# A change to a kernel

A Trainium2 kernel in Tile. Each change is traced through the code before it is run; then its result is given, and at the end why.

## The inputs

From the reference program:

~~~python
D_MODEL = 1024
BATCH = 1
SEQ = 1024
DEPTH = 1
DEC_BATCH = 1
DEC_SEQ = 512
PAST_LEN = 128
D_RNN = D_MODEL
RG_BLOCKS = 16
RG_BW = D_RNN // RG_BLOCKS
RG_C = 8.0
CONV_W = 4
CONV_LEFT = 2
HEAD_DIM = 64
HEADS_PER_GROUP = 8
ATT_GROUPS = ((128, 1), (512, 4), (2048, 16))
N_GROUPS = len(ATT_GROUPS)
ATT_W = N_GROUPS * HEADS_PER_GROUP * HEAD_DIM
ATT_OUT = HEADS_PER_GROUP * HEAD_DIM
ATT_BLOCK = 64
ROT_DIM = HEAD_DIM // 4
ROPE_THETA = 500000.0
D_FF = ((-(-8 * D_MODEL // 3) + 255) // 256) * 256
N_MOD = 6
EPS = 1e-6
NEG_INF = -1e30
IN_SPLITS = (D_RNN, 2 * D_RNN, 2 * D_RNN + ATT_W, 2 * D_RNN + 2 * ATT_W, 2 * D_RNN + 3 * ATT_W)
IN_COLS = 2 * D_RNN + 3 * ATT_W + 2 * D_MODEL
kernel_name = 'griffin_dilated_window_adaln_encoder'
_drawn_inputs = setup_inputs
def setup_inputs(seed: int = 0) -> dict:
    key = jax.random.key(seed)
    ks = jax.random.split(key, 24)
    def nrm(k, shape, s):
        return jax.random.normal(k, shape, jnp.float32) * s
    a0 = jax.random.uniform(ks[15], (DEPTH, 2, D_RNN), jnp.float32, minval=0.9, maxval=0.999)
    return {
        'x_prompt': nrm(ks[0], (BATCH, SEQ, D_MODEL), 1.0),
        'x_sample': nrm(ks[1], (DEC_BATCH, DEC_SEQ, D_MODEL), 1.0),
        'c_prompt': nrm(ks[2], (BATCH, D_MODEL), 1.0),
        'c_sample': nrm(ks[3], (DEC_BATCH, D_MODEL), 1.0),
        'w_ada': nrm(ks[4], (DEPTH, D_MODEL, N_MOD * D_MODEL), 0.5 * D_MODEL ** -0.5),
        'b_ada': nrm(ks[5], (DEPTH, N_MOD * D_MODEL), 0.01),
        'norm1_g': 1.0 + nrm(ks[6], (DEPTH, D_MODEL), 0.02),
        'w_in': nrm(ks[7], (DEPTH, D_MODEL, IN_COLS), D_MODEL ** -0.5),
        'conv_w': nrm(ks[8], (DEPTH, CONV_W, D_RNN), CONV_W ** -0.5),
        'conv_b': nrm(ks[9], (DEPTH, D_RNN), 0.01),
        'rg_wa': nrm(ks[10], (DEPTH, 2, RG_BLOCKS, RG_BW, RG_BW), RG_BW ** -0.5),
        'rg_ba': nrm(ks[11], (DEPTH, 2, RG_BLOCKS, RG_BW), 0.01),
        'rg_wx': nrm(ks[12], (DEPTH, 2, RG_BLOCKS, RG_BW, RG_BW), RG_BW ** -0.5),
        'rg_bx': nrm(ks[13], (DEPTH, 2, RG_BLOCKS, RG_BW), 0.01),
        'rg_lambda': jnp.log(a0) - jnp.log1p(-a0),
        'w_br_rnn': nrm(ks[16], (DEPTH, D_RNN, D_MODEL), D_RNN ** -0.5),
        'w_br_attn': nrm(ks[17], (DEPTH, ATT_OUT, D_MODEL), ATT_OUT ** -0.5),
        'w_out': nrm(ks[18], (DEPTH, D_MODEL, D_MODEL), D_MODEL ** -0.5),
        'norm2_g': 1.0 + nrm(ks[19], (DEPTH, D_MODEL), 0.02),
        'w_ffn_in': nrm(ks[20], (DEPTH, D_MODEL, 2 * D_FF), D_MODEL ** -0.5),
        'w_ffn_out': nrm(ks[21], (DEPTH, D_FF, D_MODEL), D_FF ** -0.5),
        'final_g': 1.0 + nrm(ks[22], (D_MODEL,), 0.02),
    }
def setup_inputs(seed=0):
    import zlib
    import numpy as np
    out = dict(_drawn_inputs(seed))
    spreads = {}
    factors = {'b_ada': 4.696,
     'norm1_g': 8.0,
     'conv_b': 8.0,
     'rg_ba': 41.61,
     'rg_bx': 37.085,
     'norm2_g': 8.0,
     'final_g': 8.057}
    for name, (base, spread) in spreads.items():
        noise = np.random.default_rng([zlib.crc32(name.encode()), seed]).standard_normal(out[name].shape)
        drawn = base * np.exp(spread * noise) if base else spread * noise
        out[name] = __import__('jax').numpy.asarray(drawn.astype(out[name].dtype))
    for name, factor in factors.items():
        out[name] = (out[name] * factor).astype(out[name].dtype)
    return out
~~~

## The kernel

This version passes the check below. Parts that the changes do not touch are left out, as marked.

~~~python
from collections import deque
from contextlib import ExitStack
import numpy as np
import concourse.bass as bass
import concourse.tile as tile
from concourse import mybir
from concourse._compat import with_exitstack
F32 = mybir.dt.float32
F32R = mybir.dt.float32r
BF16 = mybir.dt.bfloat16
AF = mybir.ActivationFunctionType
ALU = mybir.AluOpType
PSUM = bass.MemoryType.PSUM
P = 128
D = 1024
KD = 8
SEQS = ((0, 1024), (1024, 512))
T = 1536
NCH = 3
CH = 512
NT = 12
NFF = 22
# ... lines 23 to 30 stand in the diff
    blocks, tiles = [], []
    if g == 2:
        for i in range(NT):
            blocks.append((P * i, P))
            tiles.append((P * i, P, 256 if i < 8 else 384, [(i, 0, P)]))
        return blocks, tiles
    for base, n in SEQS:
        L = n // d
        for r in range(d):
            b = base + r * L
            if L == P:
                blocks.append((b, P))
                tiles.append((b, P, 64, [(len(blocks) - 1, 0, P)]))
# ... lines 44 to 46 left out
            for a, e in zip(edges[:-1], edges[1:]):
                blocks.append((b + a, e - a))
            for i in range(L // P):
                lo, hi = max(0, P * i - 64), min(L, P * i + 192)
                use = []
                for m in (first + i, first + i + 1):
                    o, w = blocks[m]
                    use.append((m, o - b - lo, w))
                tiles.append((b + lo, hi - lo, 64 if i == 0 else 0, use))
    return blocks, tiles
@with_exitstack
def encoder_kernel(
    ctx: ExitStack, tc: tile.TileContext,
    x, cT, c, w_ada1, w_ada2, b_ada1, vecs, final_g, w_in, w_bra, w_brb, w_out, w_fi, w_fo, gw,
    rope, mask, ident, y_prompt, y_sample, dbg=None, manual=True,
):
    nc = tc.nc
    v, s, g_, pe, sp = nc.vector, nc.scalar, nc.gpsimd, nc.tensor, nc.sync
    def dram(name, shape):
# ... lines 66 to 72 stand in the diff
    x1d = dram("x1d", [T, D])
    ffd = dram("ffd", [NFF, P, T])
    gtd = dram("gtd", [2, 2, D])
    if manual:
        ctx.enter_context(tc.manual_schedule())
    const = ctx.enter_context(tc.tile_pool(name="const", bufs=1))
    act1 = ctx.enter_context(tc.tile_pool(name="act1", bufs=6))
    wts = ctx.enter_context(tc.tile_pool(name="wts", bufs=2))
    tmp = ctx.enter_context(tc.tile_pool(name="tmp", bufs=2))
    psm = ctx.enter_context(tc.tile_pool(name="psm", bufs=4, space=PSUM))
    pss = ctx.enter_context(tc.tile_pool(name="pss", bufs=4, space=PSUM))
    def mmb():
        return psm.tile([P, CH], F32, tag="mm", name="mm")
    def sdb():
        return pss.tile([P, CH], F32, tag="sd", name="sd")
    idt = const.tile([P, P], F32, name="idt")
    vec = const.tile([P, 144], F32, name="vec")
    AB = const.tile([P, 4, 2, KD], F32, name="AB")
    mod = const.tile([P, 4, 2, KD], F32, name="mod")
    st = const.tile([P, 64], F32, name="st")
    side = deque()
    debt = [0.0]
    def drive(gen, rate=1.0):
        for _ in gen:
            debt[0] += rate
            while debt[0] >= 1.0:
                debt[0] -= 1.0
                if side:
                    side.popleft()()
    def drain():
        while side:
            side.popleft()()
    class Stream:
        def __init__(self, srcs, pool=wts, shape=(P, KD, P), raw="raw", hi="hi", lo="lo", rb=None):
            self.srcs, self.pool, self.shape = srcs, pool, list(shape)
            self.tags, self.rb = (raw, hi, lo), rb
            self.raws, self.parts = {}, {}
            self.nl = self.ns = 0
        def load(self, n):
            while self.nl < min(n, len(self.srcs)):
                t = self.pool.tile(self.shape, F32, tag=self.tags[0], bufs=self.rb, name="wraw")
                sp.dma_start(out=t, in_=self.srcs[self.nl])
# ... lines 115 to 120 stand in the diff
                lo = self.pool.tile(self.shape, F32R, tag=self.tags[2], name="wlo")
                split(t, hi, lo)
                self.parts[self.ns] = (hi, lo)
                self.ns += 1
        def get(self, i):
            self.load(i + 1)
            self.split(i + 1)
            return self.parts.pop(i)
        def ahead(self, i):
            self.load(i + 2)
            self.split(i + 2)
            self.load(i + 3)
    def split(t, hi, lo):
        s.copy(out=hi, in_=t)
        v.tensor_tensor(out=lo, in0=t, in1=hi.bitcast(F32), op=ALU.subtract)
    def mm3(ps, w, xs, nk, k0=0, first=True, last=True):
        hi, lo = w
        xh, xl = xs
        for k in range(k0, nk):
            a = first and k == 0
            z = last and k == nk - 1
# ... lines 142 to 149 left out
        v.reciprocal(out=dst, in_=b)
# ... lines 151 to 154 left out
    sp.dma_start(out=vec, in_=vecs)
    sp.dma_start(out=idt, in_=ident)
# ... lines 157 to 168 left out
    zs = Stream([w_in[i].rearrange("p (k m) -> p k m", k=KD) for i in zorder])
    p0s = ctx.enter_context(ExitStack())
    p0 = p0s.enter_context(tc.tile_pool(name="p0", bufs=1))
# ... lines 172 to 175 left out
    sp.dma_start(out=ct, in_=cT)
    sp.dma_start(out=cb, in_=c.partition_broadcast(P))
# ... lines 178 to 182 left out
        sp.dma_start(out=a, in_=x[t * P:(t + 1) * P, :])
# ... lines 184 to 223 left out
    def h_tiles():
        h.append(tuple(act1.tile([P, KD, CH], F32R, tag="a", name=nm) for nm in ("hh", "hl")))
    def h_tr(cc, k):
        ps = sdb()
# ... lines 228 to 230 left out
    def h_ev(cc, k, ps):
        hh, hl = h[cc]
        q = 0 if cc < 2 else 1
        tt = p0.tile([P, CH], F32, tag="ht", bufs=3, name="ht")
# ... lines 235 to 239 left out
    sp.dma_start(out=b1, in_=b_ada1)
# ... lines 241 to 272 left out
    def zgroup(w, cc, xs=None, nk=KD):
        hh, hl = xs if xs is not None else h[cc]
        hi, lo = w
        ps = mmb()
        W = (lambda k: hi[:, k], lambda k: lo[:, k])
        X = (lambda k: hh[:, k], lambda k: hl[:, k])
        half = nk // 2
        mm3(ps, W, X, half, last=False)
        yield None
        mm3(ps, W, X, nk, k0=half, first=False)
        yield ps
    zi = [0]
# ... lines 285 to 288 left out
        for cc in range(NCH):
# ... lines 290 to 308 left out
        for cc in range(1, NCH):
# ... lines 310 to 318 left out
    def mg_evac(i):
        def f(ps, cc):
            t = tmp.tile([P, CH], F32, tag="t2", name="gs")
            s.activation(out=t, in_=ps, func=AF.Sigmoid)
            g_.dma_start(out=gated[i, :, cc * CH:(cc + 1) * CH], in_=t)
        return f
# ... lines 325 to 331 left out
    with ExitStack() as sc:
        pr = sc.enter_context(tc.tile_pool(name="pr", bufs=1))
# ... lines 334 to 342 left out
        v.reciprocal(out=tb, in_=tb)
# ... lines 344 to 358 left out
            def f(ps, cc):
                o = 2 + cc * CH if cc < 2 else 1028
                s.copy(out=xp[:, o:o + CH], in_=ps)
            return f
        def gr_evac(gg):
            def f(ps, cc):
                s.copy(out=gg[:, cc * CH:(cc + 1) * CH], in_=ps)
# ... lines 366 to 369 left out
        for i in range(1):
            gparts.append([pr.tile([P, 4, P], F32R, name=f"g{nm}{i}") for nm in ("hi", "lo")])
# ... lines 372 to 381 left out
        def rnn_side(j, xp, gwp):
# ... lines 383 to 397 left out
            def gate(cc, dd):
                def f():
                    hi, lo = gwp
                    cols = slice(cc * CH, (cc + 1) * CH)
                    for a, nm in enumerate((f"r{dd}", f"i{dd}")):
                        q = 2 * dd + a
                        ps = sdb()
                        pe.matmul(ps, lhsT=hi[:, q], rhs=R["xh"][:, cols], start=True, stop=False)
                        pe.matmul(ps, lhsT=hi[:, q], rhs=R["xl"][:, cols], start=False, stop=False)
                        pe.matmul(ps, lhsT=lo[:, q], rhs=R["xh"][:, cols], start=False, stop=True)
                        s.activation(out=R[nm][:, cols], in_=ps, func=AF.Sigmoid,
                                     bias=vec[:, 56 + 8 * q + j:57 + 8 * q + j])
                return f
            def decay(dd):
                def f():
                    r, i = R[f"r{dd}"], R[f"i{dd}"]
                    a0 = R[f"a{dd}"] = big("a0")
                    s.activation(out=a0, in_=r, func=AF.Exp, scale=kk[:, 1, dd, j:j + 1])
                    s.activation(out=r, in_=r, func=AF.Tanh, scale=kk[:, 2, dd, j:j + 1])
                    g_.tensor_tensor(out=i, in0=i, in1=R["xc"], op=ALU.mult)
                    v.scalar_tensor_tensor(out=r, in0=a0, scalar=1.0, in1=r, op0=ALU.add, op1=ALU.mult)
                    v.tensor_scalar(out=a0, in0=r, scalar1=-1.0, scalar2=1.0, op0=ALU.mult, op1=ALU.add)
                    v.scalar_tensor_tensor(out=r, in0=a0, scalar=1.0, in1=r, op0=ALU.add, op1=ALU.mult)
# ... lines 421 to 425 left out
                def f():
                    r, i, a0 = R[f"r{dd}"], R[f"i{dd}"], R[f"a{dd}"]
                    v.tensor_tensor(out=i, in0=i, in1=r, op=ALU.mult)
                    for b0, n in SEQS:
                        a_, u_, o_ = a0[:, b0:b0 + n], i[:, b0:b0 + n], r[:, b0:b0 + n]
                        if dd:
                            a_, u_, o_ = a_[:, ::-1], u_[:, ::-1], o_[:, ::-1]
                        v.tensor_tensor_scan(out=o_, data0=a_, data1=u_, initial=0.0, op0=ALU.mult, op1=ALU.add)
# ... lines 434 to 473 left out
        drain()
    with ExitStack() as sc:
        pa = sc.enter_context(tc.tile_pool(name="pa", bufs=2))
        rp = pa.tile([P, 2, T], F32, name="rp", bufs=1)
        mk = pa.tile([P, 512], F32, name="mk", bufs=1)
        sp.dma_start(out=rp, in_=rope)
        sp.dma_start(out=mk, in_=mask)
        def fold(dst, cc, d):
            if cc < 2:
                n = CH // d
                return dst[:, 0:1024].rearrange("p (r l) -> p l r", r=d)[:, cc * n:(cc + 1) * n, :]
            return dst[:, 1024:T].rearrange("p (r l) -> p l r", r=d)
        def unf(t, d):
            return t.rearrange("p (l r) -> p l r", r=d)
        def rope_evac(dst, d, scale):
            def f(ps, cc):
                t1 = pa.tile([P, CH], F32, tag="t1", name="t1")
                sh = pa.tile([P, CH], F32, tag="sh", name="sh")
                cols = slice(cc * CH, (cc + 1) * CH)
                v.scalar_tensor_tensor(out=t1, in0=ps, scalar=scale, in1=rp[:, 0, cols], op0=ALU.mult, op1=ALU.mult)
                v.stream_shuffle(sh, ps, SHUF)
                v.scalar_tensor_tensor(out=sh, in0=sh, scalar=scale, in1=rp[:, 1, cols], op0=ALU.mult, op1=ALU.mult)
                v.tensor_tensor(out=fold(dst, cc, d), in0=unf(t1, d), in1=unf(sh, d), op=ALU.add)
            return f
        def v_evac(dst, d):
# ... lines 499 to 505 stand in the diff
            nfull = sum(1 for b in blocks if b[1] == P)
            pos = {b: n for n, b in enumerate(order)}
            vt = pa.tile([P, 16, P], F32, tag="vt", name="vt")
            def vts(lo, hi):
                def f():
                    ps = sdb()
                    n0 = order[lo]
                    w = blocks[n0][1]
                    for n in range(lo, hi):
                        o, w = blocks[order[n]]
                        pe.transpose(ps[:w, (n - lo) * P:(n - lo + 1) * P], vf[:, o:o + w], idt)
                    s.copy(out=vt[:w, lo:hi, :], in_=ps[:w, :(hi - lo) * P].rearrange("p (n m) -> p n m", m=P))
                return f
            slots = []
            for a, b in ((0, nfull), (nfull, len(order))):
                for lo in range(a, b, 4):
                    slots.append([vts(lo, min(lo + 4, b))])
            S = {}
            def stA(i):
                def f():
# ... lines 526 to 532 stand in the diff
                    for e in range(2):
                        r = slice(64 * e, 64 * e + 64)
                        pe.matmul(ps[e][:, :n], lhsT=qf[r, P * i:P * i + P], rhs=kf[r, ks:ks + n],
                                  start=True, stop=True)
# ... lines 537 to 546 stand in the diff
                def f():
                    use = tiles[i][3]
                    sm, ot = S[i]
                    ps = sdb().rearrange("p (b e m) -> p b e m", b=2, e=2)
                    pt = pa.tile([P, 2, 2, P], F32, tag="pt", name="pt")
                    for b, (m, o, w) in enumerate(use):
                        for e in range(2):
                            pe.transpose(ps[:w, b, e, :], sm[:, e, o:o + w], idt)
                    if len(use) == 2 and use[0][2] == use[1][2]:
                        v.tensor_copy(out=pt, in_=ps)
                    else:
                        for b, (m, o, w) in enumerate(use):
                            v.tensor_copy(out=pt[:w, b], in_=ps[:w, b])
                    S[i] = pt, ot
                return f
            def stC(i):
                def f():
                    use = tiles[i][3]
                    pt, ot = S.pop(i)
                    tt = i % 4
                    if tt == 0:
                        S["o"] = sdb()
                    ps = S["o"]
                    for e in range(2):
                        for b, (m, o, w) in enumerate(use):
                            pe.matmul(ps[:, tt * P + 64 * e:tt * P + 64 * e + 64], lhsT=pt[:w, b, e, :],
# ... lines 573 to 581 stand in the diff
                fs = []
                if 0 <= i - 2:
                    fs.append(stC(i - 2))
                if 0 <= i - 1 < NT:
                    fs.append(stB(i - 1))
                if i < NT:
                    fs.append(stA(i))
                slots.append(fs)
# ... lines 590 to 595 stand in the diff
                vf = pa.tile([P, T], F32, tag="vf", bufs=1, name="vf")
# ... lines 597 to 603 stand in the diff
    a2 = ctx.enter_context(ExitStack())
    act2 = a2.enter_context(tc.tile_pool(name="act2", bufs=4))
    def big2(nm, shape, dt=F32R):
        return act2.tile(shape, dt, tag="b", name=nm)
    att = []
    rnn = []
    def ada_slots(sl, first, last):
        def start():
            sp.dma_start(out=sl[:, 0:2, :], in_=c.partition_broadcast(P))
            s.activation(out=sl[:, 0:2, :], in_=sl[:, 0:2, :], func=AF.Silu)
            load(8 * first)
            load(8 * first + 1)
        def load(n):
            sp.dma_start(out=sl[:, 2 + n % 2, :], in_=w_ada2[8 + n])
        def ttr(n, q):
            def f():
                jk = tmp.tile([P, D], BF16, tag="t2", name="jk")
                v.tensor_tensor_reduce(out=jk, in0=sl[:, 2 + n % 2, :], in1=sl[:, q, :], scale=1.0, scalar=0.0,
                                       op0=ALU.mult, op1=ALU.add, accum_out=mod[:, n // 8, q, n % 8:n % 8 + 1])
                if q and n + 2 < 8 * last:
                    load(n + 2)
            return f
        def bias():
            bb = vec[:, 112:144].rearrange("p (a k) -> p a k", k=KD)
            for q in range(2):
                v.tensor_tensor(out=mod[:, first:last, q], in0=mod[:, first:last, q], in1=bb[:, first:last], op=ALU.add)
        return [start] + [ttr(n, q) for n in range(8 * first, 8 * last) for q in range(2)] + [bias]
    def gate_rows(i, m):
        ps = sdb()
        pe.transpose(ps[:16, :P], mod[:, m].rearrange("p a k -> p (a k)"), idt)
        gt = tmp.tile([16, P], F32, tag="t2", name="gt")
        s.copy(out=gt, in_=ps[:16, :P])
        g_.dma_start(out=gtd[i].rearrange("q (k p) -> (q k) p", p=P), in_=gt)
    def ada_second():
        def done():
            g2 = vec[:, 8:16].unsqueeze(1).to_broadcast([P, 2, KD])
            v.scalar_tensor_tensor(out=AB[:, 2], in0=mod[:, 2], scalar=1.0, in1=g2, op0=ALU.add, op1=ALU.mult)
            v.tensor_copy(out=AB[:, 3], in_=mod[:, 1])
# ... lines 642 to 689 stand in the diff
                cc = t // 4
                if t % 4 == 0:
                    att.append(big2("att", [P, 2, 4, CH]))
                ps = sdb()
                for j in range(4):
                    pe.transpose(ps[:, j * P:(j + 1) * P], a[:, j, :], idt)
                cols = slice((t % 4) * P, (t % 4 + 1) * P)
                ps3 = ps.rearrange("p (j m) -> p j m", j=4)
# ... lines 698 to 705 stand in the diff
                        tr(i - 2)
                    if i < NT:
                        work(i)
                        if i + 2 < NT:
                            load(i + 2)
                side.append(f)
# ... lines 712 to 717 stand in the diff
            rnn.append((rh, rl))
            def f(k):
                a = wts.tile([P, 2, CH], F32, tag="raw", name="rraw")
                sp.dma_start(out=a, in_=rnnd[k:k + 2, :, cc * CH:(cc + 1) * CH].rearrange("k p n -> p k n"))
# ... lines 722 to 741 stand in the diff
        glist = [(j + e, cc) for j in range(0, KD, 2) for cc in range(NCH) for e in range(2)]
        def gload(n):
            if n < KD * NCH:
                j, cc = glist[n]
# ... lines 746 to 756 stand in the diff
                if ps is not None:
                    v.tensor_tensor(out=gr, in0=ps, in1=gr, op=ALU.mult)
                yield
            for ps in zgroup(wb, cc, (att[cc][:, 0], att[cc][:, 1]), 4):
                if ps is not None:
                    v.tensor_tensor(out=ga, in0=ps, in1=ga, op=ALU.mult)
                    t = tmp.tile([P, CH], F32, tag="t2", name="mo")
# ... lines 764 to 784 stand in the diff
            ww = {}
            for n, (j, cc) in enumerate(glist):
                if cc == 0:
                    ww[j] = was.get(j), wbs.get(j)
                if n == len(glist) - 3:
                    while side:
                        side.popleft()()
                if cc == 2 and j % 2 == 0:
                    was.load(j + 4)
                    wbs.load(j + 3)
                yield from mgroup(*ww[j], j, cc)
                gload(n + 2)
                if cc == 2:
                    was.split(j + 3)
# ... lines 799 to 804 stand in the diff
        drive(merge(), 0.7)
# ... lines 806 to 812 stand in the diff
        gt1 = {}
        def wo_tile(t):
            q = 0 if t < 8 else 1
            if q not in gt1:
                gt1[q] = pw.tile([P, D], F32, tag="gt", name="gt1")
                sp.dma_start(out=gt1[q], in_=gtd[0, q:q + 1, :].partition_broadcast(P).rearrange("p a d -> p (a d)"))
            xin = pw.tile([P, D], F32, tag="xin", bufs=2, name="xin")
            sp.dma_start(out=xin, in_=x[t * P:(t + 1) * P, :])
            mh, ml = ms.get(t)
            pp = [mmb(), mmb()]
            for k in range(KD):
                wh, wl_ = wo[k // 4]
                kk_ = k % 4
                for (lt, w) in ((mh, wh), (mh, wl_), (ml, wh)):
                    for e in range(2):
                        pe.matmul(pp[e], lhsT=lt[:, k], rhs=w[:, kk_, e * CH:(e + 1) * CH],
                                  start=(k == 0 and lt is mh and w is wh), stop=(k == KD - 1 and lt is ml))
                if k == 1:
                    ms.ahead(t)
                if k == KD - 1:
# ... lines 833 to 841 left out
            xs = pw.tile([P, D], F32, tag="xs", name="xs")
            rstd(st[:, 48:49], st[:, 2 * t:2 * t + 1], 1)
            v.tensor_scalar(out=xs, in0=xin, scalar1=st[:, 48:49], scalar2=None, op0=ALU.mult)
            def f():
                cc = t // 4
                if t % 4 == 0:
                    h2tiles(cc)
                cols = slice((t % 4) * P, (t % 4 + 1) * P)
                for b in range(2):
                    ps = sdb()
                    tt = tmp.tile([P, 4, P], F32, tag="t2", name="tt")
                    for n in range(4):
                        k = 4 * b + n
                        pe.transpose(ps[:, n * P:(n + 1) * P], xs[:, k * P:(k + 1) * P], idt)
                    for n in range(4):
                        k = 4 * b + n
                        s.activation(out=tt[:, n], in_=ps[:, n * P:(n + 1) * P], func=AF.Identity,
                                     scale=AB[:, 2, q, k:k + 1], bias=AB[:, 3, q, k:k + 1])
                    hi = h2[cc][0][:, 4 * b:4 * b + 4, cols]
                    v.tensor_copy(out=hi, in_=tt)
                    v.tensor_tensor(out=h2[cc][1][:, 4 * b:4 * b + 4, cols], in0=tt, in1=hi.bitcast(F32),
                                    op=ALU.subtract)
# ... lines 864 to 876 left out
    with ExitStack() as sc:
        pf = sc.enter_context(tc.tile_pool(name="pf", bufs=1))
        sg = {}
        def fg_evac(ps, cc):
            sg[cc] = pf.tile([P, CH], F32, tag="sg", bufs=4, name="sg")
# ... lines 882 to 891 left out
        def ffn_in():
# ... lines 893 to 896 left out
            for i in range(2, 2 * NFF):
# ... lines 898 to 902 left out
                if i == 2:
                    while side:
                        side.popleft()()
                    side.extend(ada_slots(act1.tile([P, 4, D], F32, tag="a", name="ada"), 3, 4))
                    side.append(lambda: gate_rows(1, 3))
                if i == 2 * NFF - 3:
                    fos.load(2)
                    fos.split(1)
                if i == 2 * NFF - 2:
                    ffs.load(2)
            ffs.split(1)
        drive(ffn_in(), 0.7)
    a2.close()
    with ExitStack() as sc:
        po = sc.enter_context(tc.tile_pool(name="po", bufs=1))
        fgb = po.tile([P, D], F32, name="fgb")
        sp.dma_start(out=fgb, in_=final_g.partition_broadcast(P))
        gt2 = {}
        n = 0
        for cc in range(NCH):
            q = 0 if cc < 2 else 1
            if q not in gt2:
# ... lines 925 to 932 stand in the diff
                fh, fl = ffs.get(n)
                wh, wl_ = fos.get(n)
                for t in range(4):
                    for k2 in range(2):
                        k = 2 * kp + k2
                        cols = slice(t * P, (t + 1) * P)
                        for (lt, w) in ((fh, wh), (fh, wl_), (fl, wh)):
                            for e in range(2):
                                pe.matmul(pp[t][e], lhsT=lt[:, k2, cols], rhs=w[:, k2, e * CH:(e + 1) * CH],
                                          start=(k == 0 and lt is fh and w is wh), stop=(k == NFF - 1 and lt is fl))
                    if t == 0:
# ... lines 944 to 955 stand in the diff
                    cols = slice(e * CH, (e + 1) * CH)
                    v.tensor_tensor(out=a[:, cols], in0=a[:, cols], in1=xs[t][:, cols], op=ALU.add)
                    s.activation(out=xs[t][:, cols], in_=a[:, cols], func=AF.Square,
                                 accum_out=st[:, 8 * e + t:8 * e + t + 1])
                v.tensor_tensor(out=st[:, 16 + t:17 + t], in0=st[:, t:t + 1], in1=st[:, 8 + t:9 + t], op=ALU.add)
                rstd(st[:, 20 + t:21 + t], st[:, 16 + t:17 + t], 1)
                if tt < 8:
                    dst = y_prompt[0, tt * P:(tt + 1) * P, :]
                else:
                    dst = y_sample[0, (tt - 8) * P:(tt - 7) * P, :]
                for e in range(2):
                    cols = slice(e * CH, (e + 1) * CH)
                    v.scalar_tensor_tensor(out=a[:, cols], in0=a[:, cols], scalar=st[:, 20 + t:21 + t],
                                           in1=fgb[:, cols], op0=ALU.mult, op1=ALU.mult)
                    (sp if last else g_).dma_start(out=dst[:, cols], in_=a[:, cols])
            if last:
                for t in range(4):
                    scale(t)
                    post(t)
            else:
# ... lines 976 to 982 stand in the diff
def cols(a):
    return np.ascontiguousarray(a.reshape(-1, KD, P).transpose(2, 0, 1)).reshape(P, -1)
def layouts(i):
    i = {k: np.asarray(a) for k, a in i.items()}
    w_ada, b_ada = i["w_ada"][0], i["b_ada"][0]
    o = {}
    o["x"] = np.concatenate([i["x_prompt"][0], i["x_sample"][0]], 0)
    o["c"] = np.concatenate([i["c_prompt"], i["c_sample"]], 0)
    o["cT"] = np.ascontiguousarray(o["c"].reshape(2, KD, P).transpose(2, 1, 0))
    sc1 = w_ada[:, D:2 * D].reshape(4, 2, P, 2, CH).transpose(3, 0, 2, 1, 4)
    o["w_ada1"] = np.ascontiguousarray(sc1).reshape(2, 4, P, D)
    rest = np.concatenate([w_ada[:, :D], w_ada[:, 2 * D:]], 1)
    o["w_ada2"] = np.ascontiguousarray(rest.T.reshape(40, P, D))
    o["b_ada1"] = np.ascontiguousarray(np.broadcast_to(b_ada[D:2 * D], (2, D)))
    rb = np.stack([i["rg_ba"][0], i["rg_bx"][0]], 1).reshape(4, D)
    conv_w = i["conv_w"][0].reshape(4, KD, P).transpose(2, 1, 0).reshape(P, 32)
    o["vecs"] = np.concatenate([
        cols(i["norm1_g"][0]), cols(i["norm2_g"][0]), conv_w, cols(i["conv_b"][0]),
        cols(rb), cols(i["rg_lambda"][0]), cols(b_ada[:D]), cols(b_ada[2 * D:].reshape(4, D))], 1)
    o["final_g"] = i["final_g"]
    o["w_in"] = tiled(i["w_in"][0])
    o["w_bra"] = tiled(i["w_br_rnn"][0])
# ... lines 1005 to 1033 left out
def kernel(**inputs):
# ... lines 1035 to 1039 left out
    for name in _INS:
        a = np.ascontiguousarray(host[name])
        arrays[f"in_{name}_dram"] = a
        args.append(nc.dram_tensor(f"in_{name}_dram", a.shape, mybir.dt.from_np(a.dtype), kind="ExternalInput").ap())
    for i, (shape, dtype) in enumerate(_OUTS):
        dt = mybir.dt.from_np(np.dtype(dtype))
        args.append(nc.dram_tensor(f"out_{i}_dram", shape, dt, kind="ExternalOutput").ap())
# ... lines 1047 to 1050 left out
~~~

## The check

Each version is built for the chip and then run in the instruction-level simulator with its race detector on. The run must end, and the outputs must be finite and agree with the reference within bounds. A version can fail by a data race, a semaphore race, a deadlock, NaN or inf, wrong values, a read of memory that it has not written, or a refusal by the build. The simulator fills memory that was never written with NaN and refuses most reads of bytes that still belong to an earlier tile. Tile gives a tile its slot at its first write; tiles of one tag take their slots in the order in which the code first writes them, while other ready work may be reordered; a deadlock over slots is found when the kernel is built.

## Change 1, to the kernel above

~~~diff
--- before.py
+++ after.py
@@ -23,8 +23,7 @@
 EPS = 1e-6
 DILS = (1, 4, 16)
 BIG = 1e30
-FILL, NR, NA = (1, 3, 5), 3, 3
-OW = 132
+FILL, NR, NA = (2, 5), 3, 3
 SHUF = list(range(8, 16)) + list(range(8)) + list(range(16, 32))
 def att_plan(g):
     d = DILS[g]
@@ -66,7 +65,8 @@
         if dbg is not None and name in dbg:
             return dbg[name]
         return tc.dram_tile(shape, F32, name=name)
-    od = [dram(f"od{g}", [T, 4, OW]) for g in range(3)]
+    od = [dram(f"od{g}", [T, 4, P]) for g in range(3)]
+    statd = dram("statd", [3, T, 16])
     rnnd = dram("rnnd", [KD, P, T])
     gated = dram("gated", [16, P, T])
     mergd = dram("mergd", [KD, P, T])
@@ -115,6 +115,7 @@
                 self.raws[self.nl] = t
                 self.nl += 1
         def split(self, n):
+            self.load(n)
             while self.ns < min(n, len(self.srcs)):
                 t = self.raws.pop(self.ns)
                 hi = self.pool.tile(self.shape, F32R, tag=self.tags[1], name="whi")
@@ -499,7 +500,7 @@
             def f(ps, cc):
                 s.copy(out=fold(dst, cc, d), in_=unf(ps, d))
             return f
-        def att_side(g, j, qf, kf, vf):
+        def att_side(g, j, qf, kf, vf, sg):
             blocks, tiles = att_plan(g)
             order = [b for b in range(len(blocks)) if blocks[b][1] == P] + \
                     [b for b in range(len(blocks)) if blocks[b][1] != P]
@@ -526,7 +527,7 @@
                     ks, n, mc, use = tiles[i]
                     tt = i % 4
                     if tt == 0:
-                        S["ot"] = pa.tile([P, 4, OW], F32, tag="ot", name="ot")
+                        S["ot"] = pa.tile([P, 4, P], F32, tag="ot", name="ot")
                     ot = S["ot"]
                     ps = [sdb(), sdb()]
                     sm = pa.tile([P, 2, 256], F32, tag="sm", bufs=2, name="sm")
@@ -537,10 +538,10 @@
                     for e in range(2):
                         v.tensor_tensor_reduce(out=sm[:, e, :n], in0=ps[e][:, :n], in1=mk[:, mc:mc + n],
                                                scale=1.0, scalar=BIG, op0=ALU.add, op1=ALU.min,
-                                               accum_out=ot[:, tt, P + e:P + e + 1])
+                                               accum_out=sg[:, i, 4 * j + e:4 * j + e + 1])
                     for e in range(2):
                         s.activation(out=sm[:, e, :n], in_=sm[:, e, :n], func=AF.Exp, scale=-1.0,
-                                     bias=ot[:, tt, P + e:P + e + 1], accum_out=ot[:, tt, P + 2 + e:P + 3 + e])
+                                     bias=sg[:, i, 4 * j + e:4 * j + e + 1], accum_out=sg[:, i, 4 * j + 2 + e:4 * j + 3 + e])
                     S[i] = sm, ot
                 return f
             def stB(i):
@@ -573,9 +574,11 @@
                                       rhs=vt[:w, pos[m], 64 * e:64 * e + 64],
                                       start=(b == 0), stop=(b == len(use) - 1))
                     if tt == 3:
-                        s.copy(out=ot[:, :, :P], in_=ps.rearrange("p (t m) -> p t m", m=P))
+                        s.copy(out=ot, in_=ps.rearrange("p (t m) -> p t m", m=P))
                         r0 = (i - 3) * P
                         g_.dma_start(out=od[g][r0:r0 + 4 * P, j, :].rearrange("(t p) m -> p t m", p=P), in_=ot)
+                        if i == NT - 1 and j == 3:
+                            g_.dma_start(out=statd[g].rearrange("(t p) m -> p t m", p=P), in_=sg)
                 return f
             nv = len(slots)
             for i in range(NT + 2):
@@ -590,6 +593,7 @@
             for fs in slots:
                 side.append(lambda fs=fs: [f() for f in fs])
         for g in range(3):
+            sg = pa.tile([P, NT, 16], F32, tag="sg", bufs=2, name="sg")
             for j in range(4):
                 qf = pa.tile([P, T], F32, tag="qk", bufs=4, name="qf")
                 kf = pa.tile([P, T], F32, tag="qk", bufs=4, name="kf")
@@ -597,7 +601,7 @@
                 drive(ztile(rope_evac(qf, DILS[g], -0.125)))
                 drive(ztile(rope_evac(kf, DILS[g], 1.0)))
                 drive(ztile(v_evac(vf, DILS[g])))
-                att_side(g, j, qf, kf, vf)
+                att_side(g, j, qf, kf, vf, sg)
         for _ in range(NA):
             drive(mg_tile())
         drain()
@@ -642,48 +646,54 @@
         return ada_slots(big2("ada", [P, 4, D], F32), 0, 3) + [done, lambda: gate_rows(0, 0)]
     with ExitStack() as sc:
         pc = sc.enter_context(tc.tile_pool(name="pc", bufs=2))
-        sm8 = pc.tile([P, 12, 16], F32, name="sm8", bufs=1)
         def comb():
             S = {}
+            ring = big2("ring", [P, 4096], F32)
+            def tok(a, g, t):
+                d = DILS[g]
+                src, tt = (a[0:1024], t) if t < 8 else (a[1024:T], t - 8)
+                n = P // d
+                return src.rearrange("(r l) m -> l r m", r=d)[tt * n:(tt + 1) * n]
             def load(t):
-                o3 = pc.tile([P, 3, 4, OW], F32, tag="o3", bufs=2, name="o3")
+                o3 = ring[:, (t % 2) * 1536:(t % 2 + 1) * 1536].rearrange("p (g m) -> p g m", g=3)
                 for g in range(3):
-                    d = DILS[g]
-                    if t < 8:
-                        src, tt = od[g][0:1024], t
-                    else:
-                        src, tt = od[g][1024:T], t - 8
-                    n = P // d
-                    src = src.rearrange("(r l) j m -> l r (j m)", r=d)[tt * n:(tt + 1) * n]
-                    sp.dma_start(out=o3[:, g].rearrange("p j m -> p (j m)"), in_=src)
+                    sp.dma_start(out=o3[:, g], in_=tok(od[g].rearrange("t j m -> t (j m)"), g, t))
                 S[t] = o3
+            s3 = pc.tile([P, 3, NT, 16], F32, name="s3", bufs=1)
+            w3 = pc.tile([P, 3, NT, 8], F32, name="w3", bufs=1)
+            u3 = pc.tile([P, NT, 8], F32, name="u3", bufs=1)
+            u4 = pc.tile([P, NT, 8], F32, name="u4", bufs=1)
+            def weights():
+                for g in range(3):
+                    for t in range(NT):
+                        sp.dma_start(out=s3[:, g, t, :], in_=tok(statd[g], g, t))
+            def weights2():
+                sv = s3.rearrange("p g t (j a e) -> p g a (t j) e", a=2, e=2)
+                wv = w3.rearrange("p g t (j e) -> p g (t j) e", e=2)
+                uv, uw = (a.rearrange("p t (j e) -> p (t j) e", e=2) for a in (u3, u4))
+                v.tensor_tensor(out=uv, in0=sv[:, 0, 0], in1=sv[:, 1, 0], op=ALU.min)
+                v.tensor_tensor(out=uv, in0=uv, in1=sv[:, 2, 0], op=ALU.min)
+                for g in range(3):
+                    v.tensor_tensor(out=wv[:, g], in0=uv, in1=sv[:, g, 0], op=ALU.subtract)
+                s.activation(out=w3, in_=w3, func=AF.Exp)
+                v.tensor_tensor(out=uv, in0=wv[:, 0], in1=sv[:, 0, 1], op=ALU.mult)
+                for g in (1, 2):
+                    v.tensor_tensor(out=uw, in0=wv[:, g], in1=sv[:, g, 1], op=ALU.mult)
+                    v.tensor_tensor(out=uv, in0=uv, in1=uw, op=ALU.add)
+                v.reciprocal(out=u3, in_=u3)
+                for g in range(3):
+                    v.tensor_tensor(out=w3[:, g], in0=w3[:, g], in1=u3, op=ALU.mult)
             def work(t):
                 o3 = S[t]
-                k = sm8
-                sh = [P, 4, 2]
-                mn = [o3[:, g, :, P:P + 2] for g in range(3)]
-                ls = [o3[:, g, :, P + 2:P + 4] for g in range(3)]
-                def w(i):
-                    return k[:, i, 0:8].rearrange("p (j e) -> p j e", e=2)
-                v.tensor_tensor(out=w(0), in0=mn[0], in1=mn[1], op=ALU.min)
-                v.tensor_tensor(out=w(0), in0=w(0), in1=mn[2], op=ALU.min)
+                full = [P, 8, 64]
                 for g in range(3):
-                    v.tensor_tensor(out=w(1 + g), in0=w(0), in1=mn[g], op=ALU.subtract)
-                s.activation(out=k[:, 4:7, 0:8], in_=k[:, 1:4, 0:8], func=AF.Exp)
-                for g in range(3):
-                    v.tensor_tensor(out=w(7 + g), in0=w(4 + g), in1=ls[g], op=ALU.mult)
-                v.tensor_tensor(out=w(10), in0=w(7), in1=w(8), op=ALU.add)
-                v.tensor_tensor(out=w(10), in0=w(10), in1=w(9), op=ALU.add)
-                v.reciprocal(out=w(11), in_=w(10))
-                for g in range(3):
-                    v.tensor_tensor(out=w(7 + g), in0=w(4 + g), in1=w(11), op=ALU.mult)
-                full = [P, 4, 2, 64]
-                for g in range(3):
-                    o = o3[:, g, :, 0:P].rearrange("p j (e m) -> p j e m", e=2)
-                    v.tensor_tensor(out=o, in0=o, in1=w(7 + g).unsqueeze(3).to_broadcast(full), op=ALU.mult)
-                a = pc.tile([P, 4, P], F32, tag="at", bufs=2, name="at")
-                v.tensor_tensor(out=a, in0=o3[:, 0, :, 0:P], in1=o3[:, 1, :, 0:P], op=ALU.add)
-                v.tensor_tensor(out=a, in0=a, in1=o3[:, 2, :, 0:P], op=ALU.add)
+                    o = o3[:, g].rearrange("p (h m) -> p h m", m=64)
+                    w = w3[:, g, t].unsqueeze(2).to_broadcast(full)
+                    (g_ if g == 0 else v).tensor_tensor(out=o, in0=o, in1=w, op=ALU.mult)
+                af = ring[:, 3072 + (t % 2) * 512:3072 + (t % 2 + 1) * 512]
+                a = af.rearrange("p (j m) -> p j m", j=4)
+                v.tensor_tensor(out=af, in0=o3[:, 1], in1=o3[:, 2], op=ALU.add)
+                v.tensor_tensor(out=af, in0=af, in1=o3[:, 0], op=ALU.add)
                 S[t] = a
             def tr(t):
                 a = S.pop(t)
@@ -698,8 +708,11 @@
                 hi = att[cc][:, 0, :, cols]
                 s.copy(out=hi, in_=ps3)
                 v.tensor_tensor(out=att[cc][:, 1, :, cols], in0=ps3, in1=hi.bitcast(F32), op=ALU.subtract)
+            weights()
             load(0)
             load(1)
+            side.extend([lambda: None] * 6)
+            side.append(weights2)
             for i in range(NT + 2):
                 def f(i=i):
                     if i >= 2:
@@ -712,6 +725,8 @@
         comb()
         while mgi[0] < 14:
             drive(mg_tile(), 0.8)
+        drain()
+    with ExitStack() as sc:
         def rnn_load(cc):
             rh = act1.tile([P, KD, CH], F32R, tag="a", name="rh")
             rl = act1.tile([P, KD, CH], F32R, tag="a", name="rl")
@@ -722,20 +737,9 @@
                 split(a, rh[:, k:k + 2], rl[:, k:k + 2])
             for k in range(0, KD, 2):
                 side.append(lambda k=k: f(k))
-        i0 = zi[0]
-        wl = [zs.get(i0), zs.get(i0 + 1)]
-        def last2():
-            for cc in range(NCH):
-                for n in range(2):
-                    for ps in zgroup(wl[n], cc):
-                        if ps is not None:
-                            mg_evac(14 + n)(ps, cc)
-                        yield
-                rnn_load(cc)
-        drive(last2(), 1.0)
-    wo = []
-    was = Stream([w_bra[j].rearrange("p (k m) -> p k m", k=KD) for j in range(KD)])
-    with ExitStack() as sc:
+        wo = []
+        was = Stream([w_bra[j].rearrange("p (k m) -> p k m", k=KD) for j in range(KD)])
+        ms = Stream([mergd[:, :, t * P:(t + 1) * P].rearrange("k p n -> p k n") for t in range(NT)])
         pb = sc.enter_context(tc.tile_pool(name="pb", bufs=2))
         wbs = Stream([w_brb[j].rearrange("p (k m) -> p k m", k=4) for j in range(KD)], pool=pb, shape=(P, 4, P), rb=1)
         gq = deque()
@@ -746,11 +750,28 @@
                 r = []
                 for e in range(2):
                     t = pb.tile([P, CH], F32, tag=f"g{e}", bufs=2, name="gt")
-                    sp.dma_start(out=t, in_=gated[8 * e + j, :, cc * CH:(cc + 1) * CH])
+                    g_.dma_start(out=t, in_=gated[8 * e + j, :, cc * CH:(cc + 1) * CH])
                     r.append(t)
                 gq.append(r)
-        gload(0)
-        gload(1)
+        i0 = zi[0]
+        wl = [zs.get(i0), zs.get(i0 + 1)]
+        def last2():
+            for cc in range(NCH):
+                for n in range(2):
+                    for ps in zgroup(wl[n], cc):
+                        if ps is not None:
+                            mg_evac(14 + n)(ps, cc)
+                        yield
+                    if cc == 2:
+                        was.split(n + 1)
+                        wbs.split(n + 1)
+                        if n == 0:
+                            wbs.load(2)
+                rnn_load(cc)
+                if cc == 1:
+                    side.append(lambda: (was.load(1), wbs.load(1), gload(0), gload(1)))
+                    side.append(lambda: was.load(2))
+        drive(last2(), 1.5)
         def mgroup(wa, wb, j, cc):
             gr, ga = gq.popleft()
             for ps in zgroup(wa, cc, rnn[cc]):
@@ -764,21 +785,21 @@
                     g_.tensor_tensor(out=t, in0=gr, in1=ga, op=ALU.add)
                     g_.dma_start(out=mergd[j, :, cc * CH:(cc + 1) * CH], in_=t)
                 yield
+        raws = deque()
+        def wload(k):
+            a = wts.tile([P, D], F32, tag="raw", name="woraw")
+            sp.dma_start(out=a, in_=w_out[k])
+            raws.append(a)
         def wo_load():
-            raws = deque()
-            def load(k):
-                a = wts.tile([P, D], F32, tag="raw", name="woraw")
-                sp.dma_start(out=a, in_=w_out[k])
-                raws.append(a)
             def f(k):
                 if k % 4 == 0:
                     wo.append(tuple(act1.tile([P, 4, D], F32R, tag="a", name=nm) for nm in ("woh", "wol")))
                 hi, lo = wo[k // 4]
                 split(raws.popleft(), hi[:, k % 4], lo[:, k % 4])
+                if k == 1:
+                    ms.split(1)
                 if k + 2 < KD:
-                    load(k + 2)
-            load(0)
-            load(1)
+                    wload(k + 2)
             for k in range(KD):
                 side.append(lambda k=k: f(k))
         def merge():
@@ -799,6 +820,9 @@
                     was.load(j + 4)
                     wbs.split(j + 3)
                     wbs.load(j + 4)
+                if n == len(glist) - 5:
+                    wload(0)
+                    wload(1)
                 if n == len(glist) - 3:
                     wo_load()
         side.extend(ada_second())
@@ -806,7 +830,6 @@
     h2 = []
     with ExitStack() as sc:
         pw = sc.enter_context(tc.tile_pool(name="pw", bufs=1))
-        ms = Stream([mergd[:, :, t * P:(t + 1) * P].rearrange("k p n -> p k n") for t in range(NT)])
         def h2tiles(cc):
             pool, tag = (act1, "a") if cc == 0 else (act2, "b")
             h2.append(tuple(pool.tile([P, KD, CH], F32R, tag=tag, name=nm) for nm in ("h2h", "h2l")))
@@ -925,8 +948,8 @@
                 gt2[q] = po.tile([P, D], F32, tag="gt", name="gt2")
                 sp.dma_start(out=gt2[q], in_=gtd[1, q:q + 1, :].partition_broadcast(P).rearrange("p a d -> p (a d)"))
             pp = [[(mmb if t < 2 else sdb)() for e in range(2)] for t in range(4)]
-            xin = [po.tile([P, D], F32, tag="xin", bufs=4, name="xo") for t in range(4)]
-            xs = [po.tile([P, D], F32, tag="xs", bufs=4, name="xs") for t in range(4)]
+            xin = [po.tile([P, D], F32, tag="xin", bufs=8, name="xo") for t in range(4)]
+            xs = [po.tile([P, D], F32, tag="xs", bufs=8, name="xs") for t in range(4)]
             for t in range(4):
                 g_.dma_start(out=xin[t], in_=x1d[(4 * cc + t) * P:(4 * cc + t + 1) * P, :])
             for kp in range(NFF // 2):
@@ -944,12 +967,14 @@
                         ffs.ahead(n)
                         fos.ahead(n)
                 n += 1
+                if side:
+                    side.popleft()()
             last = cc == NCH - 1
-            def scale(t):
+            def scale(t, pp=pp, xs=xs, q=q):
                 for e in range(2):
                     cols = slice(e * CH, (e + 1) * CH)
                     v.tensor_tensor(out=xs[t][:, cols], in0=pp[t][e], in1=gt2[q][:, cols], op=ALU.mult)
-            def post(t):
+            def post(t, cc=cc, xin=xin, xs=xs, last=last):
                 tt = 4 * cc + t
                 a = xin[t]
                 for e in range(2):
@@ -976,7 +1001,7 @@
                 for t in range(4):
                     scale(t)
                 for t in range(4):
-                    post(t)
+                    side.append(lambda t=t, f=post: f(t))
 def tiled(w, m=P):
     k, n = w.shape
     return np.ascontiguousarray(w.reshape(k // P, P, n // m, m).transpose(2, 1, 0, 3)).reshape(n // m, P, (k // P) * m)
~~~

### Trace

1. Hunks in order.
   - `FILL` becomes `(2, 5)` and `OW` goes.
   - `od` becomes `[T,4,P]`, and `statd [3,T,16]` is added.
   - `Stream.split` calls `self.load(n)` first.
   - `att_side` takes `sg`; its accumulators go to `sg[:, i, 4j..]`; `ot` becomes `[P,4,P]`; one `statd` DMA is added per `g`.
   - `sg` takes a tile per `g` with two bufs.
   - `comb` uses `ring` (tag "b", 4096 floats), `s3/w3/u3/u4`, batched weights and a GpSimd multiply.
   - `drain()` is added and a new scope opened; `was`, `wbs` and `ms` are created before `last2`, which now runs at rate 1.5 with prefetch entries.
   - `gload` moves to the GpSimd queue.
   - `wload` is split out and `ms.split(1)` is called in `f(1)`.
   - The final phase has `xin/xs` bufs 8, with `post` deferred into `side`.

2. `FILL`. Its uses lie in left-out lines, the order `zorder` probably among them. What is printed is `while mgi[0] < 14`, then `14 + n`, so a smaller fill count is made up in the `comb` loop. Nothing more can be shown.

3. `split` with `load`. When raws are already loaded it does nothing. Where they were missing, `raws.pop` would have raised before, so existing callers are unchanged.

4. `sg`. Does the store see all of it? Each `j` writes columns 4j+e (min) and 4j+2+e (sum) for i = 0..11, so j = 0..3 covers 16 columns. The store is in `stC(11)` with `j == 3`, queued after `stA(11)`. `sg` is an argument, so entries that spill into the next `g` keep the right tile. The third `sg` needs the first one's slot; in the queue all of g=0's entries, its DMA included, precede g=2's `stA(0)`. Closed.

5. `ot`. It is now first written by the `s.copy` in `stC(3)`, `stC(7)` and `stC(11)`, which covers all [P,4,P]. The following DMA matches `od`'s 128 columns, and no other columns are read.

6. DRAM to `s3`. `tok` for g=1, t=0 has n=32 and reads `l r m` rows 0..31 by 4, giving 128 rows of 16. For t=8 the source starts at 1024 with tt=0. The row order matches that of `od`. `weights()` runs after `drain()` in the attention scope, so all three `statd[g]` are written earlier in program order.

7. Batched weights. For `(j a e)` in `s3` the t stride is 16 and j's is 4, with 4 values of j, so `(t j)` merges. In `w3` the strides are 8 and 2, also mergeable. Every operand taken through `sv`, `wv`, `uv` and `uw` is [P,48,2]. `uv` holds the min until all three subtractions finish, then holds the sum. `w3` is exp times the reciprocal, the same formula as before. In `work`, head h=2j+e picks columns 64h, matching `(j, e, m)`. Every operand is in SBUF, so no operand's memory bars GpSimd here; the Trainium skill's PSUM page bars it only from PSUM. `weights2` sits after six empty entries and before every `work`.

8. `ring` regions. The o3 slices are 0..1535 and 1536..3071; `af` uses 3072..3583 and 3584..4095, total 4096. `load(i+2)` is emitted after `work(i)`, and `tr(i-2)` before `work(i)`, so each overwrite follows its reader and is tracked.

9. Is tag "b" short of slots? The tiles are `ring`, three `att`, then `ada`: five against 4 bufs. The order of first writes is ring, att 0, 1, 2, ada. `ada`'s first write is in `start`, after the new `drain()`, which emits `tr(11)`, the last access to `ring`. `ada` therefore waits on work already emitted. No cycle. The `h2` tiles come after merge, when att and ada are finished.

10. `last2` at rate 1.5. Each cc has 4 yields, hence 6 pops. `rnn_load(0)` adds 4 entries, all popped in cc=1. After cc=1 there are 4 entries plus the two prefetch entries, which cc=2's 6 pops run; the `gload` entry is fifth, so `gq` is filled before `mgroup` 0. Tag "raw" has 2 slots: was0 and was1 may hold both, but the queue has rnn[1]'s four entries before them, and rnn[2]'s entries are added only after `was.split(2)`. "hi/lo" hold `wl[0]`, `wl[1]`; `was.split(1)` comes after the last group using `wl[0]`, and `was.split(2)` after `wl[1]`. `wbs` has `rb=1`: load 0, split, load 1, split. Closed.

11. Merge trips. At n=4, 16 yields give about 11 pops, so rnn[2]'s four entries are done before cc=2 is read. `was.load(4)` holds raws 2 and 3; n=4 splits 2 and n=5 splits 3. By n=17 all eight `was` raws are split, so `wload(0)` and `wload(1)` at n=19 find slots.

12. `ms.split(1)` in `f(1)`. Does it demand a "hi" slot while was6 and was7 are still live? `wo_load` comes after n=21. At rate 0.7 one yield pops at most one entry, so `f(0)` is at the earliest n=22's first yield and `f(1)` its second. That yield follows the second half of `zgroup(wa)`, the last use of was6 by then. The slot is obtainable.
    For raw: w2 takes w0's slot, ms0 takes w1's and is split at once, and w3 takes ms0's slot. With slots drawn from whatever is free, nothing waits on later work.
    `mergd` columns 0:128 are cc=0, last written at n=19 with j=7, so that store is earlier and tracked. `ms.get(0)` later pops the stored part.

13. `wo` tiles. wo[0] needs rnn[0] (last read n=19), wo[1] needs rnn[1] (last read n=21). Both are earlier.

14. Final phase. `pp`, `xs`, `q`, `cc`, `xin` and `last` are bound as defaults, so deferral keeps them. cc=0's four posts pop at kp 0..3 of cc=1, before cc=2 needs those slots among 8. cc=1's posts pop within cc=2's 11 kps, before `last` posts reuse `st`. `scale` still empties PSUM immediately, and `post` uses no bank in the printed lines. `gt2[1]` replaces `gt2[0]` after cc=1's scale.
    Space grows 32 KiB, but `act2`'s 4 × 16 KiB is closed. Act1 96, wts 24, tmp about 4 and po 72 make about 196 KiB plus small constants, under about 208 KiB; where `fos` and `ffs` live is left out.

15. Forecast. No printed line leads to a fault. The riskiest new access is the `ms.split(1)` slot demand, closed by the rate 0.7 pacing against `zgroup(wa)`'s second yield. Next is the fifth "b" tile, closed by `drain()`. Residual risk lies in the unseen `FILL` uses and the unseen pools of the final phase. A pass is expected.

Verdict before the run: it passes the check (chance of passing: 80 in 100).

### Result

The version passed the check.

## Why change 1 passed

A near version deadlocked:

~~~text
DeadlockException: Deadlock detected!
Tile wraw_12412 (needed by I-12413, InstDMACopy from kernel.py::114) is waiting for a slot of tag 'raw' of pool 'wts' (bufs=2); all of that tag's slots are held by woraw_12376, woraw_12397.
If the tiles on a line above must be live at the same time, raise bufs= for their tag or give some of them another tag.
  line 1072, in kernel: with tile.TileContext(nc) as tc:
~~~

From that version to this one:

~~~diff
--- before.py
+++ after.py
@@ -797,10 +797,10 @@
                 hi, lo = wo[k // 4]
                 split(raws.popleft(), hi[:, k % 4], lo[:, k % 4])
+                if k == 1:
+                    ms.split(1)
                 if k + 2 < KD:
                     wload(k + 2)
             for k in range(KD):
                 side.append(lambda k=k: f(k))
-                if k == 2:
-                    side.append(lambda: ms.split(1))
         def merge():
             ww = {}
~~~

The place that nearly broke is the shared tag `raw` of pool `wts` (2 slots), used by the `w_out` rows and by the first `ms` tile.

In the passing version `f(1)` splits row 1 and so frees its slot. Only row 2, loaded in `f(0)`, is then held. `ms.split(1)` loads its tile into the free slot and splits it in the same call, and only afterwards does `wload(3)` ask for a slot. Every wait is on a split already emitted.

In the near version `ms.split(1)` was queued behind `f(2)`. `f(1)` had loaded row 3 and `f(2)`, after splitting row 2, row 4. Both slots then held rows whose splits, in `f(3)` and `f(4)`, come later in the queue. The message states this: `wraw_12412` waits for tag 'raw', "held by woraw_12376, woraw_12397". That these are rows 3 and 4 follows from the code; the message does not give row numbers.

The deciding rule, from the check's statement of Tile, the message and the kernel's `tc.manual_schedule()`: tiles of one tag take slots in code order, and, with each engine held to code order, the build refuses a tile whose slot only work behind that tile's own split would release. The near failure arises at build, so no program reaches a chip.

The trace in hindsight. The forecast was right, and step 12 decided it: "w2 takes w0's slot, ms0 takes w1's and is split at once, and w3 takes ms0's slot" is the exact sequence that the near version lost.

Step 10 is false where it says of was0 and was1 "the queue has rnn[1]'s four entries before them". Two yields at rate 1.5 pop three entries before `was.split(1)` loads and splits was0 directly; the fourth rnn[1] entry pops after it. It stays safe because that load is split in the same call.

Step 2 rests on left-out uses of `FILL`, and step 14 on unseen pools for `fos` and `ffs`. The pass settles both doubts for build and simulator.

To carry over. When a prefetch for one stream is inserted into a queue that runs another stream on the same two-slot tag, count the tiles held at that entry and check that one slot is released by work emitted before it.
